# A change to a kernel

A Trainium2 kernel in raw Bass. Each change is traced through the code before it is run; then its result is given, and at the end why.

## The inputs

From the reference program:

~~~python
D_MODEL = 1024
BATCH = 1
SEQ = 256
DEPTH = 2
N_MIXERS = 4
RMS_EPS = 1e-6
LN_EPS = 1e-5
MLA_HEADS = 16
MLA_Q_RANK = 384
MLA_KV_RANK = 256
MLA_NOPE = 64
MLA_ROPE = 32
MLA_V = 64
ROPE_BASE = 10000.0
Q_BLOCK = 128
LRU_WIDTH = D_MODEL
LRU_HEADS = 8
LRU_HEAD_DIM = LRU_WIDTH // LRU_HEADS
CONV_WIDTH = 4
LRU_C = 8.0
POOL_WINDOWS = (2, 4, 8, 16)
POOL_GROUP = D_MODEL // len(POOL_WINDOWS)
GMLP_WIDTH = D_MODEL
GMLP_GROUPS = 4
GMLP_GROUP_DIM = GMLP_WIDTH // GMLP_GROUPS
GMLP_CHUNK = 128
D_FF = 3584
N_EXPERTS = 8
TOP_K = 2
MOE_BLOCK = 256
kernel_name = "hybrid_interleaved_mla_rglru_pool_gmlp_moe"
~~~

The reference program's inputs, by name, type and shape:

~~~text
x: float32 [1, 256, 1024]
positions: int32 [1, 256]
norm_mix: float32 [2, 1024]
norm_ffn: float32 [2, 1024]
norm_final: float32 [1024]
mla_w_in: float32 [1, 1024, 672]
mla_q_norm: float32 [1, 384]
mla_kv_norm: float32 [1, 256]
mla_w_uq: float32 [1, 384, 1536]
mla_w_ukv: float32 [1, 256, 2048]
mla_w_o: float32 [1, 1024, 1024]
lru_w_in: float32 [1, 1024, 2048]
lru_conv_w: float32 [1, 4, 1024]
lru_conv_b: float32 [1, 1024]
lru_w_a: float32 [1, 8, 128, 128]
lru_b_a: float32 [1, 1024]
lru_w_x: float32 [1, 8, 128, 128]
lru_b_x: float32 [1, 1024]
lru_lam: float32 [1, 1024]
lru_w_out: float32 [1, 1024, 1024]
pool_w_grp: float32 [0, 4, 256, 256]
pool_scale: float32 [0, 1024]
gmlp_w_in: float32 [0, 1024, 2048]
gmlp_ln_g: float32 [0, 1024]
gmlp_ln_b: float32 [0, 1024]
gmlp_w_s: float32 [0, 4, 128, 128]
gmlp_b_s: float32 [0, 4, 128]
gmlp_w_out: float32 [0, 1024, 1024]
ffn_w_gate: float32 [1, 1024, 3584]
ffn_w_up: float32 [1, 1024, 3584]
ffn_w_down: float32 [1, 3584, 1024]
moe_w_router: float32 [1, 1024, 8]
moe_w_gate: float32 [1, 8, 1024, 3584]
moe_w_up: float32 [1, 8, 1024, 3584]
moe_w_down: float32 [1, 8, 3584, 1024]
~~~

## The kernel

This version passes the check below. Parts that the changes do not touch are left out, as marked.

~~~python
from contextlib import ExitStack
import numpy as np
import concourse.bass as bass
from concourse import mybir
F32 = mybir.dt.float32
F32R = mybir.dt.float32r
BF16 = mybir.dt.bfloat16
I32 = mybir.dt.int32
ALU = mybir.AluOpType
ACT = mybir.ActivationFunctionType
AX = mybir.AxisListType.X
P = 128
BANK = 512
# ... lines 14 to 16 left out
def trunk(nc, x, positions, norm_mix, norm_ffn, norm_final, mla_w_in, mla_q_norm, mla_kv_norm,
# ... lines 18 to 20 left out
    T, D = x.shape[1], x.shape[2]
    TT, KT = T // P, D // P
# ... lines 23 to 26 left out
    HEADS, V = 16, 64
    NOPE = V
    QK = NOPE + ROPE
    SCALE = float(QK) ** -0.5
    F = ffn_w_gate.shape[2]
    E = moe_w_router.shape[2]
    STEPS = F // BANK
    BLOCKS = 3
    SLOT_TOKENS = 32 * BLOCKS
    SLOTS = 6
    RING = 14
    UNIT = 2048
    CONV = lru_conv_w.shape[1]
    assert T == 256 and D == 1024 and F % BANK == 0 and LAT == 672
    with ExitStack() as ctx:
        def sb(stack, name, shape, dt):
            return stack.enter_context(nc.sbuf_tensor(name, shape, dt))
        def sem(name):
            return ctx.enter_context(nc.semaphore(name))
        raw = sb(ctx, "raw", [P, SLOTS, UNIT], F32)
# ... lines 47 to 49 left out
        par = sb(ctx, "par", [P, 64], F32)
# ... lines 51 to 58 left out
        psum = ctx.enter_context(nc.psum_tensor("psum", [P, 8, BANK], F32))
        with ExitStack() as split:
# ... lines 61 to 70 left out
            with ExitStack() as s:
                gain_ffn = sb(s, "gain_ffn", [P, D], F32)
                xn_ffn = sb(s, "xn_ffn", [P, TT, D], F32)
                xTh_ffn = sb(s, "xTh_ffn", [P, KT, T], F32R)
                xTl_ffn = sb(s, "xTl_ffn", [P, KT, T], F32R)
                hid_f = sb(s, "hid_f", [P, TT, BANK], F32)
                hTh_f = sb(s, "hTh_f", [P, TT, 4, P], F32R)
                hTl_f = sb(s, "hTl_f", [P, TT, 4, P], F32R)
            with ExitStack() as s:
                gain_lru = sb(s, "gain_lru", [P, 2 * D], F32)
                xn_lru = sb(s, "xn_lru", [P, TT, D], F32)
                xTh_lru = sb(s, "xTh_lru", [P, KT, T], F32R)
# ... lines 83 to 101 stand in the diff
            hT = sb(s, "hT", [P, 3, 4, SLOT_TOKENS], F32)
            hid = sb(s, "hid", [SLOT_TOKENS, BANK], F32)
            onehot = sb(s, "onehot", [P, TT, SLOT_TOKENS], F32)
            onehot_T = sb(s, "onehot_T", [SLOT_TOKENS, T], F32)
            before = sb(s, "before", [P, P], F32)
# ... lines 107 to 131 left out
        decay = gain_lru.rearrange("p (c t) -> p c t", t=T)
        drive = x_br[:, :, CONV - 1:]
        CB, BA, LAM = 32, 40, 56
        states = xn_lru.rearrange("p a (c t) -> p (a c) t", t=T)
        landed = [sem(f"landed{n}") for n in range(SLOTS)]
        hi_done = [sem(f"hi_done{n}") for n in range(SLOTS)]
        lo_done = [sem(f"lo_done{n}") for n in range(SLOTS)]
        used = [sem(f"used{n}") for n in range(SLOTS)]
# ... lines 140 to 145 stand in the diff
            return n % SLOTS, LRU_BASE + n // SLOTS + 1
        x_in = [sem(f"x_in{t}") for t in range(TT)]
        x_again = sem("x_again")
        gain_lat = sem("gain_lat")
        wx_landed = sem("wx_landed")
# ... lines 151 to 153 left out
        mult_in = sem("mult_in")
        mult_ready = sem("mult_ready")
# ... lines 156 to 203 left out
        pads = sem("pads")
# ... lines 205 to 207 left out
        xbr_copied = sem("xbr_copied")
        gate_ps = sem("gate_ps")
        gate_copied = sem("gate_copied")
        xc_ready = sem("xc_ready")
        xc_hi = sem("xc_hi")
# ... lines 213 to 225 stand in the diff
        xT_moe_v = sem("xT_moe_v")
        logit_ps = sem("logit_ps")
        top_diff = sem("top_diff")
        top_exp = sem("top_exp")
        mask_ready = sem("mask_ready")
        rank_ps = sem("rank_ps")
        plan_ready = sem("plan_ready")
        m_landed = landed + [sem(f"m_landed{n}") for n in range(SLOTS, RING)]
        m_used = used + [sem(f"m_used{n}") for n in range(SLOTS, RING)]
# ... lines 235 to 262 left out
        L_X, L_AX, L_G, L_OUT = 0, 4, 5, 9
# ... lines 264 to 273 left out
        def unit(t, s, b):
            return t[:, s, 0:UNIT // b * b].rearrange("p (a b) -> p a b", b=b)
        def load(sp, use, src):
            s, n = use
            if not isinstance(n, int) or n > 1:
                sp.wait_ge(lo_done[s], n - 1)
            a, b = src.shape[1], src.shape[2]
            dst = raw[:, s, 0:a * b].rearrange("p (a b) -> p a b", b=b)
            sp.dma_start(dst, src).then_inc(landed[s], 16)
        def split_hi(act, use, width=UNIT):
            s, n = use
            act.wait_ge(landed[s], n * 16)
            if not isinstance(n, int) or n > 1:
                act.wait_ge(used[s], n - 1)
            act.activation(w_hi[:, s, 0:width], raw[:, s, 0:width], ACT.Copy).then_inc(hi_done[s], 1)
        def split_lo(eng, use, width=UNIT):
            s, n = use
            eng.wait_ge(hi_done[s], n)
            eng.tensor_tensor(w_lo[:, s, 0:width], raw[:, s, 0:width], w_hi[:, s, 0:width].bitcast(F32),
                              ALU.subtract).then_inc(lo_done[s], 1)
# ... lines 294 to 296 left out
        def product(pe, out_ap, terms, start=True, stop=True, marks=(), units=()):
            marks, units = dict(marks), dict(units)
            for n, (sh, sl, mh, ml) in enumerate(terms):
                if n in units:
                    ready(pe, units[n])
                first, last = start and n == 0, stop and n == len(terms) - 1
                lone = dict(skip_group_check=True) if not (start and stop) else {}
                pe.matmul(out_ap, sh, mh, start=first, stop=False, **lone)
                pe.matmul(out_ap, sh, ml, start=False, stop=False, **lone)
                mm = pe.matmul(out_ap, sl, mh, start=False, stop=last, **lone)
                if n in marks:
                    mm.then_inc(marks[n], 1)
        def transpose_tokens(pe, phase, src):
            for t in range(TT):
                pe.wait_ge(xn_ready, TT * phase + t + 1)
                for h in range(2):
                    for a in range(4):
                        kt = 4 * h + a
                        mm = pe.transpose(psum[:, 2 * t + h, a * P:(a + 1) * P],
                                          src[:, t, kt * P:(kt + 1) * P], ident[:])
                    mm.then_inc(xT_ps, 1)
        def xT_high(act, phase, dst):
            for t in range(TT):
                for h in range(2):
                    act.wait_ge(xT_ps, 4 * phase + 2 * t + h + 1)
                    act.activation(dst[:, 4 * h:4 * h + 4, t * P:(t + 1) * P],
                                   psum[:, 2 * t + h].rearrange("p (a b) -> p a b", b=P),
                                   ACT.Copy).then_inc(xT_hi, 1)
        def xT_low(dve, phase, dst, high):
            for t in range(TT):
                for h in range(2):
                    dve.wait_ge(xT_hi, 4 * phase + 2 * t + h + 1)
                    area = (slice(None), slice(4 * h, 4 * h + 4), slice(t * P, (t + 1) * P))
                    dve.tensor_tensor(dst[area], psum[:, 2 * t + h].rearrange("p (a b) -> p a b", b=P),
                                      high[area].bitcast(F32), ALU.subtract).then_inc(xT_lo, 1)
# ... lines 332 to 346 left out
        def done(eng, n, j, u):
            s, lap = place(j, u)
            eng.wait_ge(m_used[s], laps(s, n, lap + 1))
        BANK_G, BANK_U, BANK_Y, BANK_T = 0, 1, (2, 3), (4, 5)
        MAIN_BANKS = [6, 7, 2, 3, 0, 1]
        QUARTERS = [slice(32 * n, 32 * (n + 1)) for n in range(4)]
        SLOT_ROWS = slice(0, SLOT_TOKENS)
        ITEMS = [(b, d) for d in range(2) for b in range(BLOCKS)]
        H_BUF = [0, 1, 0, 1, 0, 1, 2]
# ... lines 356 to 358 left out
        def _(sp):
            for t in range(TT):
                sp.dma_start(res[:, t, :], x[0, t * P:(t + 1) * P, :]).then_inc(x_in[t], 16)
# ... lines 362 to 365 left out
            sp.wait_ge(heads_over, 1)
            sp.dma_start(res[:], x[0].rearrange("(t p) d -> p t d", p=P)).then_inc(x_again, 16)
# ... lines 368 to 370 left out
            for n in range(len(lru_units)):
                s, c = lru_use(n)
                if n != L_AX:
                    load(sp, (s, c), lru_units[n])
                    continue
                sp.wait_ge(lo_done[s], c - 1)
                half = UNIT // 2
                sp.dma_start(raw[:, s, 0:half].rearrange("p (h j) -> p h j", j=P),
                             lru_w_a[0].rearrange("h i j -> i h j")).then_inc(landed[s], 16)
                sp.dma_start(raw[:, s, half:UNIT].rearrange("p (h j) -> p h j", j=P),
                             lru_w_x[0].rearrange("h i j -> i h j")).then_inc(wx_landed, 16)
            def expert_units(n, e, first, last):
                for at in range(first, last):
# ... lines 384 to 393 stand in the diff
                    sp.dma_start(ring(s).rearrange("p (a b) -> p a b", b=src.shape[2]), src).then_inc(m_landed[s], 16)
            def pass_units(n0):
                with sp.Fori(0, E - 1) as e:
                    expert_units(n0 + e, e, RING, len(UNITS))
# ... lines 398 to 401 left out
            sp.wait_ge(plan_ready, 1)
            n_pass = sp.value_load(n_pass_i[0:1, 0:1], min_val=1, max_val=3)
# ... lines 404 to 407 left out
            for t in range(TT):
                sp.wait_ge(out_ready, t + 1)
                sp.dma_start(out[0, t * P:(t + 1) * P, :], xn_out[:, t, :]).then_inc(stored, 16)
            sp.wait_ge(stored, 16 * TT)
        @block.gpsimd
        def _(pool):
            links = [0]
            def link(ins):
                links[0] += 1
                ins.then_inc(pool_link, 1)
                pool.wait_ge(pool_link, links[0])
# ... lines 419 to 435 left out
            roots = [0]
            def inverse_roots(at, width):
                roots[0] += 1
                pool.wait_ge(var_ready, roots[0])
# ... lines 440 to 485 left out
            token_roots()
            with pool.Fori(0, STEPS) as i:
                split_lo(pool, (SLOTS - 1, i + FFN_BASE + 1))
            pool.wait_ge(xn_ready, 2 * TT)
# ... lines 490 to 498 stand in the diff
            pool.memset(ones[:], 1.0).then_inc(moe_const, 1)
            pool.memset(before[:], 1.0).then_inc(moe_const, 1)
            pool.wait_ge(moe_const, 2)
            pool.affine_select(out=before[:], in_=before[:], compare_op=ALU.is_gt, fill=0.0, base=0,
# ... lines 503 to 511 left out
        def _(act):
            def copy(dst, src):
                return act.activation(dst, src, ACT.Copy)
# ... lines 515 to 521 left out
            for t in range(TT):
                for b, (c0, c1) in enumerate([(0, BANK), (BANK, LAT)]):
                    if t == TT - 1 and b == 1:
                        act.wait_ge(used[mla_use(W_UQ - 1)[0]], 1)
                    else:
                        act.wait_ge(lat_ps, 2 * t + b + 1)
                    copy(latent[:, t, c0:c1], psum[:, 4 + 2 * t + b, 0:c1 - c0]).then_inc(lat_ready, 1)
# ... lines 529 to 535 left out
            for t in range(TT):
                for b in range(3):
                    if t == TT - 1 and b == 2:
                        act.wait_ge(used[mla_use(W_UKV - 1)[0]], mla_use(W_UKV - 1)[1])
# ... lines 540 to 545 left out
            for t in range(TT):
                for b in (0, 1):
                    act.wait_ge(kv_ps, 4 * t + b + 1)
                    src = psum[:, KV_BANKS[t][b]].rearrange("p (h c) -> p h c", h=4)
                    copy(k[:, t, 4 * b:4 * b + 4, 0:NOPE], src[:, :, 0:NOPE]).then_inc(kv_copied_a, 1)
# ... lines 551 to 554 left out
            def qk_copy(h):
                act.wait_ge(qkT_ps, h + 1)
                copy(qkT[0:QK, h % 2, :], psum[0:QK, h % 2, :]).then_inc(qkT_ready, 1)
            def exps(h):
                act.wait_ge(max_ready, h + 1)
                b = h % 2
                for r, (c0, c1) in enumerate([(0, P), (P, 3 * P)]):
                    act.activation(probs[:, b, c0:c1], probs[:, b, c0:c1], ACT.Exp, scale=SCALE,
                                   bias=nmx[:, 2 * b + r:2 * b + r + 1],
                                   accum_out=tot[:, 2 * b + r:2 * b + r + 1]).then_inc(exp_ready, 1)
            def pT_copy(h):
                act.wait_ge(probsT_ps, h + 1)
                copy(probs_T[:, h % 2, :], psum[:, 4 + h % 2, 0:3 * P]).then_inc(probsT_ready, 1)
            def o_high(g):
                act.wait_ge(o_ps, g + 1)
                copy(xTh_mla[:, g, :], psum[:, 6 + g % 2, 0:T]).then_inc(o_hi, 1)
# ... lines 571 to 582 left out
            act.activation(sp_t[:, 0], sp_t[:, 1], ACT.Exp, scale=-1.0).then_inc(sp_exp, 1)
# ... lines 584 to 586 left out
            with act.Fori(0, STEPS) as i:
                split_hi(act, (4, i + FFN_BASE + 1))
                act.wait_ge(fg_ps, i + 1)
                act.activation(hid_f[:, 0], psum[:, 0], ACT.Tanh, scale=0.5).then_inc(f_tanh, 1)
                split_hi(act, (5, i + FFN_BASE + 1))
                act.wait_ge(used[1], i + FFN_BASE + 1)
                act.activation(hid_f[:, 1], psum[:, 2], ACT.Tanh, scale=0.5).then_inc(f_tanh, 1)
                for t in range(TT):
                    act.wait_ge(fT_ps, i * TT + t + 1)
                    copy(hTh_f[:, t], psum[:, 2 * t].rearrange("p (a b) -> p a b", b=P)).then_inc(fT_hi, 1)
                    for s in (2 * t, 2 * t + 1):
                        split_hi(act, (s, i + FFN_BASE + 2))
            s_ax = lru_use(L_AX)
            act.wait_ge(wx_landed, 16)
            split_hi(act, s_ax)
            xT_high(act, 2, xTh_lru)
            split_hi(act, lru_use(L_G))
            def x_copy(c):
                s, n = lru_use(L_X + c // 2)
                if c % 2 == 0:
                    act.wait_ge(xbr_ps, c // 2 + 1)
# ... lines 608 to 613 stand in the diff
                    act.wait_ge(ri_ps, c - 1)
                copy(xch[:, c % 2], states[:, c]).then_inc(xc_hi, 1)
            def sigmoids(c):
                if c < KT - 1:
                    act.wait_ge(ri_ps, c + 1)
                else:
                    act.wait_ge(used[s_ax[0]], s_ax[1])
# ... lines 621 to 626 stand in the diff
                    act.wait_ge(gate_ps, c // 2 + 1)
# ... lines 628 to 665 stand in the diff
                     psum[:, 2 * t].rearrange("p (a b) -> p a b", b=P)).then_inc(xT_moe_a, 1)
            act.wait_ge(top_diff, 1)
            act.activation(rs[:, 3], rs[:, 2], ACT.Exp).then_inc(top_exp, 1)
            act.wait_ge(plan_ready, 1)
            n_pass = act.value_load(n_pass_i[0:1, 0:1], min_val=1, max_val=3)
            def xg_copy_a(n):
                act.wait_ge(xg_ps, 2 * n + 1)
                copy(xg[:, 0:4, :], psum[:, BANK_T[0], 0:4 * SLOT_TOKENS].rearrange("p (a b) -> p a b", b=SLOT_TOKENS)
# ... lines 674 to 683 left out
            def tanh(n, j):
                done(act, n, j, 1)
                act.activation(hid[:], psum[SLOT_ROWS, BANK_G], ACT.Tanh, scale=0.5).then_inc(m_tanh, 1)
# ... lines 687 to 705 left out
        def _(pe):
# ... lines 707 to 709 left out
            for t in range(TT):
# ... lines 711 to 714 left out
                for b, (c0, c1) in enumerate([(0, BANK), (BANK, LAT)]):
                    terms, marks, units = [], {}, {}
                    last = t == TT - 1 and b == 1
# ... lines 718 to 731 left out
            for t in range(TT):
                pe.wait_ge(c_ready, 2 * (t + 1))
                for b, n in enumerate([4, 1]):
                    for a in range(n):
                        col = (4 * b + a) * P
                        mm = pe.transpose(psum[:, 2 * t + b, a * P:(a + 1) * P],
                                          latent[:, t, col:col + P], ident[:])
                    mm.then_inc(c_ps, 1)
            def up_projection(first, tiles, k0, banks, done):
                for t in range(TT):
                    pe.wait_ge(c_lo_s, 2 * (t + 1))
                    for b, bank in enumerate(banks[t]):
                        terms, marks, units = [], {}, {}
                        last = t == TT - 1 and b == len(banks[t]) - 1
# ... lines 746 to 768 left out
            def transpose_qk(h):
                if h >= 2:
                    pe.wait_ge(qkT_ready, h - 1)
                for n, src in enumerate([q[:, 0, h], q[:, 1, h], k[:, 0, h], k[:, 1, h]]):
                    mm = pe.transpose(psum[0:QK, h % 2, n * P:(n + 1) * P], src, ident[:])
                mm.then_inc(qkT_ps, 1)
# ... lines 775 to 782 left out
            def transpose_probs(h):
# ... lines 784 to 786 left out
                for n in range(3):
                    mm = pe.transpose(psum[:, 4 + h % 2, n * P:(n + 1) * P],
                                      probs[:, h % 2, n * P:(n + 1) * P], ident[:])
                mm.then_inc(probsT_ps, 1)
            def values(h):
# ... lines 792 to 798 left out
                mm = pe.matmul(psum[r:r + V, 6 + g % 2, P:T], v[:, 1, h * V:(h + 1) * V], p_[:, T:3 * P],
                               start=False, stop=True)
                if h % 2 == 1:
                    mm.then_inc(o_ps, 1)
# ... lines 803 to 805 left out
            for i in range(HEADS + 4):
                if 0 <= i - 3 < HEADS:
                    transpose_probs(i - 3)
                if 0 <= i - 4:
                    values(i - 4)
                if 0 <= i - 1 < HEADS:
# ... lines 812 to 818 stand in the diff
                        last = t == TT - 1 and b == 1
                        for a in range(KT):
                            s = use(first + a // 2)[0]
                            if t == 0 and b == 0 and a % 2 == 0:
                                units[a] = use(first + a // 2)
                            tok, cols = slice(t * P, (t + 1) * P), slice(b * BANK, (b + 1) * BANK)
                            terms.append((hT[:, a, tok], lT[:, a, tok], unit(w_hi, s, D)[:, a % 2, cols],
                                          unit(w_lo, s, D)[:, a % 2, cols]))
                            if last and a % 2 == 1:
# ... lines 828 to 840 stand in the diff
            transpose_tokens(pe, 1, xn_ffn)
            pe.wait_ge(xT_lo, 8)
            for b in range(4):
                pe.matmul(psum[:, 4 + b, 0:P], zeros[:], zeros[:], start=True, stop=False, skip_group_check=True)
            with pe.Fori(0, STEPS) as i:
                def half_layer(w, t, bank, marks):
                    units = {4 * h: (2 * w + h, i + FFN_BASE + 1) for h in range(2)} if t == 0 else {}
                    tok = slice(t * P, (t + 1) * P)
                    product(pe, psum[:, bank], [
                        (xTh_ffn[:, a, tok], xTl_ffn[:, a, tok], unit(w_hi, 2 * w + a // 4, BANK)[:, a % 4],
                         unit(w_lo, 2 * w + a // 4, BANK)[:, a % 4]) for a in range(KT)], marks=marks, units=units)
                def transpose_hidden(t):
                    pe.wait_ge(f_hid, i * TT + (t + 1))
                    for a in range(4):
                        mm = pe.transpose(psum[:, 2 * t, a * P:(a + 1) * P], hid_f[:, t, a * P:(a + 1) * P], ident[:])
                    mm.then_inc(fT_ps, 1)
                def down(t, b, marks):
                    units = {2 * h: (4 + h, i + FFN_BASE + 1) for h in range(2)} if t == 0 and b == 0 else {}
# ... lines 859 to 877 left out
            def channels(first, c, bank, done):
                s, n = lru_use(first + c // 2)
                if c % 2 == 0:
                    ready(pe, (s, n))
                cols = slice((c % 2) * P, (c % 2 + 1) * P)
                product(pe, psum[:, bank, 0:T], [
                    (unit(w_hi, s, 256)[:, a, cols], unit(w_lo, s, 256)[:, a, cols], xTh_lru[:, a], xTl_lru[:, a])
                    for a in range(KT)], marks={KT - 1: done if c % 2 == 0 else used[s]})
            def gates_of(c):
                s, n = lru_use(L_AX)
                if c == 0:
                    ready(pe, (s, n))
                if c >= 2:
                    pe.wait_ge(ri_ready, 2 * c - 2)
                pe.wait_ge(xc_lo, c + 1)
                for g in range(2):
                    wg_hi = unit(w_hi, s, P)[:, g * KT + c]
                    wg_lo = unit(w_lo, s, P)[:, g * KT + c]
# ... lines 896 to 915 stand in the diff
            pe.wait_ge(wr_in, 16)
            for t in range(TT):
                for a in range(KT):
                    for rows_q in QUARTERS:
                        c0 = t * P + rows_q.start
                        mm = pe.matmul(psum[rows_q, 4 + t, 0:E], xT_moe[:, a, c0:c0 + 32], wr[:, a], start=a == 0,
                                       stop=a == KT - 1, tile_position=(0, rows_q.start))
                mm.then_inc(logit_ps, 1)
# ... lines 924 to 933 left out
            def tile(rows_q, bank, cols, stationary, moving, start, stop):
                return pe.matmul(psum[rows_q, bank, cols], stationary, moving, start=start, stop=stop,
                                 tile_position=(0, rows_q.start), skip_group_check=True)
            def gather(n):
                pe.wait_ge(onehot_ready, n * 2 + 2)
                for a in range(KT):
                    cols = slice((a % 4) * SLOT_TOKENS, (a % 4 + 1) * SLOT_TOKENS)
                    for t in range(TT):
                        for rows_q in QUARTERS:
                            c0 = a * P + rows_q.start
                            mm = tile(rows_q, BANK_T[a // 4], cols, xn_moe[:, t, c0:c0 + 32], onehot[:, t],
                                      start=t == 0, stop=t == TT - 1)
                    if a % 4 == 3:
                        mm.then_inc(xg_ps, 1)
            def combine(i):
                t, d = i // 2, i % 2
                for rows_q in QUARTERS:
                    c0 = t * P + rows_q.start
                    mm = tile(rows_q, BANK_T[1], slice(0, BANK), onehot_T[:, c0:c0 + 32], y_sum[:, d * BANK:(d + 1) * BANK],
                              start=True, stop=True)
                mm.then_inc(comb_ps, 1)
# ... lines 955 to 958 left out
            def down_side(j, a, d, start, stop=False):
                for b in range(BLOCKS):
                    mm = tile(QUARTERS[b], BANK_Y[d], slice(0, BANK), hT[:, H_BUF[j], a, QUARTERS[b]],
# ... lines 962 to 966 left out
            def expert(n, first=False, last=False):
# ... lines 968 to 970 left out
                for j in range(STEPS):
# ... lines 972 to 974 left out
                    for r in range(18):
# ... lines 976 to 989 left out
                        if r < 16:
# ... lines 991 to 994 left out
                            for b in range(BLOCKS):
                                mm = tile(QUARTERS[b], (BANK_G, BANK_U)[w], slice(0, BANK), xg[:, a, QUARTERS[b]],
                                          weights(j, u, BANK)[:, a % 4], start=a == 0, stop=a == KT - 1)
                            if a % 4 == 3:
                                mm.then_inc(m_used[place(j, u)[0]], 1)
                        elif has_p:
# ... lines 1001 to 1005 left out
                            mm = down_side(pj, 3, d, start=pj == 0, stop=pj == STEPS - 1)
                            if d == 1 and pj == STEPS - 1:
                                mm.then_inc(side_ps, 1)
                        if r < 6 and has_q:
                            mm = down_main(qj, 2, r, start=False, stop=qj == STEPS - 1)
# ... lines 1011 to 1014 left out
                        if r >= 6 and has_p:
# ... lines 1016 to 1018 left out
                            mm = down_main(pj, a, i, start=pj == 0 and a == 0)
                            if r == 17:
                                mm.then_inc(m_used[place(pj, 4)[0]], 1)
            def last_down(n):
                step, j = n * STEPS, STEPS - 1
                for i in range(6):
                    mm = down_main(j - 1, 2, i, start=False)
# ... lines 1026 to 1029 left out
                for i, (a, d) in enumerate([(a, d) for a in (0, 1, 3) for d in range(2)]):
                    mm = down_side(j, a, d, start=False, stop=a == 3)
# ... lines 1032 to 1035 left out
                    mm = down_main(j, 2, i, start=False, stop=True)
# ... lines 1037 to 1054 left out
        def _(dve):
            links = [0]
            var_count = [0]
            def link(ins):
                links[0] += 1
                ins.then_inc(link_s, 1)
                dve.wait_ge(link_s, links[0])
                return ins
# ... lines 1063 to 1129 left out
            for t in range(TT):
                for b, n in enumerate([4, 1]):
                    dve.wait_ge(c_hi_s, 2 * t + b + 1)
                    area = (slice(None), slice(4 * b, 4 * b + n), slice(t * P, (t + 1) * P))
                    dve.tensor_tensor(c_lo[area], psum[:, 2 * t + b, 0:n * P].rearrange("p (a b) -> p a b", b=P),
                                      c_hi[area].bitcast(F32), ALU.subtract).then_inc(c_lo_s, 1)
# ... lines 1136 to 1139 left out
            for t in range(TT):
                for b in (2, 3):
                    if t == TT - 1 and b == 3:
                        dve.wait_ge(used[mla_use(W_O - 1)[0]], mla_use(W_O - 1)[1])
# ... lines 1144 to 1169 left out
            def o_low(g):
                dve.wait_ge(o_hi, g + 1)
                dve.tensor_tensor(xTl_mla[:, g, :], psum[:, 6 + g % 2, 0:T], xTh_mla[:, g, :].bitcast(F32),
                                  ALU.subtract).then_inc(o_lo, 1)
# ... lines 1174 to 1182 left out
            def add_projection(t, done, last_use):
                for b in range(2):
                    if t == TT - 1 and b == 1:
                        dve.wait_ge(used[last_use[0]], last_use[1])
                    else:
                        dve.wait_ge(done, 2 * t + b + 1)
# ... lines 1189 to 1192 left out
            dve.scalar_tensor_tensor(out=sp_t[:, 1], in0=par[:, LAM:LAM + KT], scalar=-1.0,
                                     in1=par[:, LAM:LAM + KT], op0=ALU.mult, op1=ALU.max).then_inc(sp_in, 1)
            link(dve.tensor_scalar(sp_t[:, 2], par[:, LAM:LAM + KT], -1.0, 0.0, ALU.mult, ALU.max))
            dve.wait_ge(sp_exp, 1)
            link(dve.tensor_scalar(sp_t[:, 3], sp_t[:, 0], 2.0, None, ALU.add))
            link(dve.reciprocal(sp_t[:, 3], sp_t[:, 3]))
            link(dve.tensor_tensor(sp_t[:, 3], sp_t[:, 0], sp_t[:, 3], ALU.mult))
            link(dve.tensor_tensor(sp_t[:, 4], sp_t[:, 3], sp_t[:, 3], ALU.mult))
            link(dve.memset(sp_t[:, 5], 0.0))
            for n in range(9, 0, -1):
                link(dve.scalar_tensor_tensor(out=sp_t[:, 5], in0=sp_t[:, 5], scalar=1.0 / (2 * n + 1),
                                              in1=sp_t[:, 4], op0=ALU.add, op1=ALU.mult))
            link(dve.scalar_tensor_tensor(out=sp_t[:, 5], in0=sp_t[:, 5], scalar=1.0, in1=sp_t[:, 3],
                                          op0=ALU.add, op1=ALU.mult))
# ... lines 1207 to 1219 stand in the diff
                                         op0=ALU.add, op1=ALU.mult).then_inc(f_mid, 1)
            def f_times_up(i, t):
                dve.wait_ge(f_mid, i * TT + (t + 1))
                if t == 0:
                    dve.wait_ge(fu_ps, i + 1)
                else:
                    dve.wait_ge(used[3], i + FFN_BASE + 1)
                dve.scalar_tensor_tensor(out=hid_f[:, t], in0=hid_f[:, t], scalar=0.5, in1=psum[:, 2 * t + 1],
                                         op0=ALU.mult, op1=ALU.mult).then_inc(f_hid, 1)
            def f_hT_low(i, t):
                dve.wait_ge(fT_hi, i * TT + (t + 1))
# ... lines 1231 to 1237 stand in the diff
                f_hT_low(i, 0)
                split_lo(dve, (0, i + FFN_BASE + 2))
# ... lines 1240 to 1247 stand in the diff
                else:
                    dve.wait_ge(used[5], FFN_BASE + STEPS)
                for b in range(2):
                    r = res[:, t, b * BANK:(b + 1) * BANK]
                    link(dve.tensor_tensor(r, r, psum[:, 4 + 2 * t + b], ALU.add))
# ... lines 1253 to 1263 stand in the diff
                                                   op0=ALU.mult, op1=ALU.add)
                    if w < CONV - 1:
                        link(ins)
                ins.then_inc(xc_ready, 1)
            def xc_low(c):
# ... lines 1269 to 1300 stand in the diff
                    dve.wait_ge(gelu_ready, 1)
# ... lines 1302 to 1312 stand in the diff
            for t in range(TT):
                dve.wait_ge(xT_ps, 4 * 3 + 2 * t + 2)
                dve.tensor_copy(xT_moe[:, 4:8, t * P:(t + 1) * P],
                                psum[:, 2 * t + 1].rearrange("p (a b) -> p a b", b=P)).then_inc(xT_moe_v, 1)
# ... lines 1317 to 1334 left out
            dve.tensor_tensor(rs[:, 2], rs[:, 1], rs[:, 0], ALU.subtract).then_inc(top_diff, 1)
            dve.tensor_tensor(rt[:, 6], rt[:, 2], rt[:, 4], ALU.add).then_inc(mask_ready, 1)
# ... lines 1337 to 1350 left out
            dve.scalar_tensor_tensor(out=n_pass_i[:], in0=rs[0:1, 6, 0:1], scalar=2 * FULL, in1=rs[0:1, 6, 1:2],
                                     op0=ALU.is_gt, op1=ALU.add).then_inc(plan_ready, 1)
# ... lines 1353 to 1363 left out
            def silu(step):
                dve.wait_ge(m_tanh, step + 1)
                dve.scalar_tensor_tensor(out=hid[:], in0=hid[:], scalar=1.0, in1=psum[SLOT_ROWS, BANK_G],
                                         op0=ALU.add, op1=ALU.mult).then_inc(m_mid, 1)
# ... lines 1368 to 1388 left out
            def sums(n):
                dve.wait_ge(main_ready, n * 6 + 6)
                dve.wait_ge(side_ps, n + 1)
                for d in range(2):
                    cols = slice(d * BANK, (d + 1) * BANK)
                    dve.tensor_tensor(y_sum[:, cols], y_main[:, cols], psum[SLOT_ROWS, BANK_Y[d]],
                                      ALU.add).then_inc(y_ready_m, 1)
            def add_result(n, e, i):
# ... lines 1397 to 1399 left out
                dve.scalar_tensor_tensor(out=r, in0=psum[:, BANK_T[1]], scalar=gates[:, t, bass.ds(e, 1)],
                                         in1=r, op0=ALU.mult, op1=ALU.add).then_inc(added, 1)
# ... lines 1402 to 1457 left out
~~~

## The check

Each version is built for the chip and then run in the instruction-level simulator with its race detector on. The run must end, and the outputs must be finite and agree with the reference within bounds. A version can fail by a data race, a semaphore race, a deadlock, NaN or inf, wrong values, a read of memory that it has not written, or a refusal by the build. The simulator fills memory that was never written with NaN and refuses most reads of bytes that still belong to an earlier tile.

## Change 1, to the kernel above

~~~diff
--- before.py
+++ after.py
@@ -83,19 +83,19 @@
                 xTl_lru = sb(s, "xTl_lru", [P, KT, T], F32R)
                 gate_br = sb(s, "gate_br", [P, KT, T], F32)
                 x_br = sb(s, "x_br", [P, KT, CONV - 1 + T], F32)
+                with ExitStack() as s2:
+                    a_sq = sb(s2, "a_sq", [P, KT // 2, T], F32)
                 xch = sb(s, "xch", [P, 2, T], F32R)
                 xcl = sb(s, "xcl", [P, 2, T], F32R)
-                a_sq = sb(s, "a_sq", [P, T], F32)
                 sp_t = sb(s, "sp_t", [P, 8, KT], F32)
         with ExitStack() as s:
             raw_more = sb(s, "raw_more", [P, 2 * SLOTS, UNIT], F32)
             xn_moe = sb(s, "xn_moe", [P, TT, D], F32)
+            with ExitStack() as s2:
+                xT_moe = sb(s2, "xT_moe", [P, KT, T], F32)
+            xn_out = sb(s, "xn_out", [P, TT, D], F32)
             gain_moe = sb(s, "gain_moe", [P, D], F32)
             gain_out = sb(s, "gain_out", [P, D], F32)
-            with ExitStack() as s2:
-                xT_moe = sb(s2, "xT_moe", [P, KT, T], F32)
-            with ExitStack() as s2:
-                xn_out = sb(s2, "xn_out", [P, TT, D], F32)
             y_main = sb(s, "y_main", [SLOT_TOKENS, D], F32)
             y_sum = sb(s, "y_sum", [SLOT_TOKENS, D], F32)
             xg = sb(s, "xg", [P, KT, SLOT_TOKENS], F32)
@@ -140,6 +140,7 @@
         FFN_BASE = 2
         LRU_BASE = FFN_BASE + STEPS
         MOE_BASE = [LRU_BASE + (13 - s + SLOTS - 1) // SLOTS for s in range(SLOTS)]
+        SPLIT_USES = [LRU_BASE + (9 - s + SLOTS - 1) // SLOTS for s in range(SLOTS)]
         def mla_use(n):
             return n % SLOTS, n // SLOTS + 1
         def lru_use(n):
@@ -213,13 +214,12 @@
         xc_lo = sem("xc_lo")
         ri_ps = sem("ri_ps")
         ri_ready = sem("ri_ready")
-        log_a = sem("log_a")
+        tap_ready = sem("tap_ready")
+        drive_ready = sem("drive_ready")
         a_ready = sem("a_ready")
         state_ready = sem("state_ready")
         gelu_ready = sem("gelu_ready")
         y_ready = sem("y_ready")
-        yT_hi = sem("yT_hi")
-        yT_lo = sem("yT_lo")
         out_ps = sem("out_ps")
         wr_in = sem("wr_in")
         xT_moe_a = sem("xT_moe_a")
@@ -384,10 +384,12 @@
                     j, u = UNITS[at]
                     s, lap = place(j, u)
                     if isinstance(n, int) and n * LAPS + lap == 0:
-                        if s < SLOTS:
+                        if s < SLOTS and MOE_BASE[s] > SPLIT_USES[s]:
+                            sp.wait_ge(used[s], MOE_BASE[s])
+                        elif s < SLOTS:
                             sp.wait_ge(lo_done[s], MOE_BASE[s])
                         else:
-                            sp.wait_ge(used[(s - SLOTS) % SLOTS], MOE_BASE[(s - SLOTS) % SLOTS])
+                            sp.wait_ge(used[s % SLOTS], SPLIT_USES[s % SLOTS])
                     else:
                         sp.wait_ge(m_used[s], laps(s, n, lap))
                     src = moe_v[u // 2][e, u % 2, j]
@@ -490,9 +492,7 @@
             gain(3, gain_lru[:, 0:D], norm_mix[1])
             pool.memset(x_br[:, :, 0:CONV - 1], 0.0).then_inc(pads, 1)
             token_roots()
-            for n in [L_AX] + [L_G + i for i in range(4)] + [L_OUT + i for i in range(4)]:
-                split_lo(pool, lru_use(n))
-            pool.wait_ge(yT_lo, 2)
+            pool.wait_ge(y_ready, 2)
             gain(4, gain_moe[:], norm_ffn[1])
             gain(5, gain_out[:], norm_final)
             pool.dma_start(wr[:], moe_w_router[0].rearrange("(k p) e -> p k e", p=P)).then_inc(wr_in, 16)
@@ -608,6 +608,11 @@
                 else:
                     act.wait_ge(used[s], n)
                 copy(x_br[:, c, CONV - 1:], psum[:, c % 2, 0:T]).then_inc(xbr_copied, 1)
+                if c == 0:
+                    act.wait_ge(pads, 1)
+                act.wait_ge(xbr_copied, c + 1)
+                act.activation(states[:, c], x_br[:, c, 0:T], ACT.Identity, scale=par[:, c:c + 1],
+                               bias=par[:, CB + c:CB + c + 1]).then_inc(tap_ready, 1)
             def xc_high(c):
                 act.wait_ge(xc_ready, c + 1)
                 if c > 1:
@@ -621,6 +626,13 @@
                 for g, dst in enumerate([decay[:, c], drive[:, c]]):
                     act.activation(dst, psum[:, 2 + c % 2, g * T:(g + 1) * T], ACT.Sigmoid,
                                    bias=par[:, BA + g * KT + c:BA + g * KT + c + 1]).then_inc(ri_ready, 1)
+            def tanhs(h):
+                for c in range(4 * h, 4 * h + 4):
+                    act.wait_ge(drive_ready, c + 1)
+                    act.activation(states[:, c], decay[:, c], ACT.Tanh, scale=sp_t[:, 1, c:c + 1]).then_inc(a_ready, 1)
+            def decays(h):
+                for c in range(4 * h, 4 * h + 4):
+                    act.activation(decay[:, c], decay[:, c], ACT.Exp, scale=sp_t[:, 7, c:c + 1]).then_inc(a_ready, 1)
             def gate_out(c, func):
                 s, n = lru_use(L_G + c // 2)
                 if c % 2 == 0:
@@ -628,38 +640,41 @@
                 else:
                     act.wait_ge(used[s], n)
                 act.activation(gate_br[:, c, :], psum[:, 4 + c % 4, 0:T], func).then_inc(gate_copied, 1)
-            SPLITS = {2: L_G + 1, 4: L_G + 2, 6: L_G + 3, 8: L_OUT, 9: L_OUT + 1, 10: L_OUT + 2}
-            for i in range(KT + 3):
-                if i < KT:
-                    x_copy(i)
-                if 0 <= i - 1 < KT:
-                    xc_high(i - 1)
-                if 0 <= i - 3 < KT:
-                    sigmoids(i - 3)
+            def roots(h):
+                act.wait_ge(mult_in, h + 1)
+                act.activation(states[:, 4 * h:4 * h + 4], states[:, 4 * h:4 * h + 4],
+                               ACT.Sqrt).then_inc(mult_ready, 1)
+            SPLITS = {3: L_G + 1, 5: L_G + 2, 7: L_G + 3}
+            for i in range(KT):
+                x_copy(i)
+                if 0 <= i - 2:
+                    xc_high(i - 2)
+                if 0 <= i - 4:
+                    sigmoids(i - 4)
                 if i in SPLITS:
                     split_hi(act, lru_use(SPLITS[i]))
+            xc_high(KT - 2)
+            sigmoids(4)
+            xc_high(KT - 1)
+            sigmoids(5)
+            tanhs(0)
+            gate_out(0, ACT.Copy)
+            sigmoids(6)
+            gate_out(1, ACT.Copy)
+            sigmoids(7)
+            gate_out(2, ACT.Copy)
+            decays(0)
+            gate_out(3, ACT.Copy)
+            tanhs(1)
+            decays(1)
             for h in range(2):
-                s4 = slice(4 * h, 4 * h + 4)
-                act.wait_ge(log_a, 4 * h + 4)
-                act.activation(states[:, s4], decay[:, s4], ACT.Tanh, scale=-1.0).then_inc(a_ready, 1)
-                act.activation(decay[:, s4], decay[:, s4], ACT.Exp).then_inc(a_ready, 1)
-            for c in range(4):
-                gate_out(c, ACT.Copy)
-            for h in range(2):
-                act.wait_ge(mult_in, 4 * h + 4)
-                act.activation(states[:, 4 * h:4 * h + 4], states[:, 4 * h:4 * h + 4],
-                               ACT.Sqrt).then_inc(mult_ready, 1)
-            gate_out(4, ACT.Gelu_apprx_tanh)
+                roots(h)
             act.wait_ge(gate_copied, 4)
             act.activation(gate_br[:, 0:4], gate_br[:, 0:4], ACT.Gelu_apprx_tanh).then_inc(gelu_ready, 1)
+            gate_out(4, ACT.Gelu_apprx_tanh)
             gate_out(5, ACT.Gelu_apprx_tanh)
-            split_hi(act, lru_use(L_OUT + 3))
             gate_out(6, ACT.Gelu_apprx_tanh)
             gate_out(7, ACT.Gelu_apprx_tanh)
-            act.wait_ge(y_ready, 1)
-            copy(xTh_lru[:, 0:4, :], states[:, 0:4, :]).then_inc(yT_hi, 1)
-            act.wait_ge(y_ready, 2)
-            copy(xTh_lru[:, 4:8, :], states[:, 4:8, :]).then_inc(yT_hi, 1)
             for t in range(TT):
                 act.wait_ge(xT_ps, 4 * 3 + 2 * t + 1)
                 copy(xT_moe[:, 0:4, t * P:(t + 1) * P],
@@ -812,7 +827,7 @@
                     scores(i - 1)
                 if i < HEADS:
                     transpose_qk(i)
-            def out_projection(use, first, hT, lT, done, rest=None):
+            def out_projection(use, first, hT, lT, done):
                 for t in range(TT):
                     for b in range(2):
                         terms, marks, units = [], {}, {}
@@ -828,13 +843,7 @@
                                 marks[a] = used[s]
                         if not last:
                             marks[KT - 1] = done
-                        if t == 0 and b == 0 and rest is not None:
-                            product(pe, psum[:, 0], terms[0:4], stop=False, units={0: units[0], 2: units[2]})
-                            pe.wait_ge(*rest)
-                            product(pe, psum[:, 0], terms[4:8], start=False, marks={3: done},
-                                    units={0: units[4], 2: units[6]})
-                        else:
-                            product(pe, psum[:, 2 * t + b], terms, marks=marks, units=units)
+                        product(pe, psum[:, 2 * t + b], terms, marks=marks, units=units)
             pe.wait_ge(o_lo, HEADS // 2)
             pe.wait_ge(probsT_ready, HEADS)
             out_projection(mla_use, W_O, xTh_mla, xTl_mla, proj_ps)
@@ -896,20 +905,38 @@
                     product(pe, psum[:, 2 + c % 2, g * T:(g + 1) * T],
                             [(wg_hi, wg_lo, xch[:, c % 2], xcl[:, c % 2])],
                             marks={} if g == 0 else {0: ri_ps if c < KT - 1 else used[s]})
-            for i in range(KT + 2):
+            for i in range(2 * KT):
                 if i < KT:
                     if i >= 2:
                         pe.wait_ge(xbr_copied, i - 1)
                     channels(L_X, i, i % 2, xbr_ps)
-                if i >= 2:
-                    gates_of(i - 2)
-            for c in range(KT):
-                if c >= 4:
-                    pe.wait_ge(gate_copied, c - 3)
-                channels(L_G, c, 4 + c % 4, gate_ps)
-            pe.wait_ge(yT_lo, 1)
+                else:
+                    c = i - KT
+                    if c >= 4:
+                        pe.wait_ge(gate_copied, c - 3)
+                    channels(L_G, c, 4 + c % 4, gate_ps)
+                if 0 <= i - 3 < KT:
+                    gates_of(i - 3)
             pe.wait_ge(ri_ready, 2 * KT)
-            out_projection(lru_use, L_OUT, xTh_lru, xTl_lru, out_ps, rest=(yT_lo, 2))
+            for h in range(2):
+                pe.wait_ge(y_ready, h + 1)
+                for t in range(TT):
+                    for b in range(2):
+                        last = t == TT - 1 and b == 1
+                        for a in range(4 * h, 4 * h + 4):
+                            s, n = lru_use(L_OUT + a // 2)
+                            if t == 0 and b == 0 and a % 2 == 0:
+                                pe.wait_ge(landed[s], n * 16)
+                            for rows_q in QUARTERS:
+                                c0 = t * P + rows_q.start
+                                mm = pe.matmul(psum[rows_q, 2 * t + b], states[:, a, c0:c0 + 32],
+                                               unit(raw, s, D)[:, a % 2, b * BANK:(b + 1) * BANK], start=a == 0,
+                                               stop=a == KT - 1, tile_position=(0, rows_q.start),
+                                               skip_group_check=True)
+                            if last and a % 2 == 1:
+                                mm.then_inc(used[s], 1)
+                        if h == 1 and not last:
+                            mm.then_inc(out_ps, 1)
             transpose_tokens(pe, 3, xn_moe)
             pe.wait_ge(xT_moe_a, TT)
             pe.wait_ge(xT_moe_v, TT)
@@ -1207,13 +1234,12 @@
             link(dve.scalar_tensor_tensor(out=sp_t[:, 6], in0=sp_t[:, 5], scalar=2.0, in1=sp_t[:, 2],
                                           op0=ALU.mult, op1=ALU.add))
             link(dve.tensor_scalar(sp_t[:, 7], sp_t[:, 6], -8.0, None, ALU.mult))
+            link(dve.tensor_scalar(sp_t[:, 1], sp_t[:, 6], 8.0, None, ALU.mult))
             dve.wait_ge(x_again, 16)
             for t in range(TT):
                 add_projection(t, proj_ps, mla_use(W_O + 3))
                 norm(t, xn_ffn, gain_ffn, gain_in[2])
             xT_low(dve, 1, xTl_ffn, xTh_ffn)
-            for s in (2, 3):
-                split_lo(dve, (s, FFN_BASE + 1))
             def f_silu(i, t):
                 dve.wait_ge(f_tanh, i * TT + (t + 1))
                 dve.scalar_tensor_tensor(out=hid_f[:, t], in0=hid_f[:, t], scalar=1.0, in1=psum[:, 2 * t],
@@ -1231,7 +1257,8 @@
                 dve.tensor_tensor(hTl_f[:, t], psum[:, 2 * t].rearrange("p (a b) -> p a b", b=P),
                                   hTh_f[:, t].bitcast(F32), ALU.subtract).then_inc(fT_lo, 1)
             with dve.Fori(0, STEPS) as i:
-                split_lo(dve, (4, i + FFN_BASE + 1))
+                for s in (2, 3, 4):
+                    split_lo(dve, (s, i + FFN_BASE + 1))
                 f_silu(i, 0)
                 f_times_up(i, 0)
                 f_silu(i, 1)
@@ -1240,8 +1267,6 @@
                 f_times_up(i, 1)
                 split_lo(dve, (1, i + FFN_BASE + 2))
                 f_hT_low(i, 1)
-                for s in (2, 3):
-                    split_lo(dve, (s, i + FFN_BASE + 2))
             for t in range(TT):
                 if t == 0:
                     dve.wait_ge(fd_ps, STEPS)
@@ -1253,11 +1278,7 @@
                 norm(t, xn_lru, gain_lru[:, 0:D], gain_in[3])
             xT_low(dve, 2, xTl_lru, xTh_lru)
             def conv(c):
-                dve.wait_ge(xbr_copied, c + 1)
-                if c == 0:
-                    dve.wait_ge(pads, 1)
-                link(dve.tensor_scalar(states[:, c], x_br[:, c, 0:T], par[:, c:c + 1], par[:, CB + c:CB + c + 1],
-                                       ALU.mult, ALU.add))
+                dve.wait_ge(tap_ready, c + 1)
                 for w in range(1, CONV):
                     ins = dve.scalar_tensor_tensor(out=states[:, c], in0=x_br[:, c, w:w + T],
                                                    scalar=par[:, w * KT + c:w * KT + c + 1], in1=states[:, c],
@@ -1269,32 +1290,25 @@
                 dve.wait_ge(xc_hi, c + 1)
                 dve.tensor_tensor(xcl[:, c % 2], states[:, c], xch[:, c % 2].bitcast(F32),
                                   ALU.subtract).then_inc(xc_lo, 1)
-            def drive_and_log(c):
+            def driven(c):
                 dve.wait_ge(ri_ready, 2 * c + 2)
-                link(dve.tensor_tensor(drive[:, c], drive[:, c], states[:, c], ALU.mult))
-                dve.tensor_scalar(decay[:, c], decay[:, c], sp_t[:, 7, c:c + 1], None,
-                                  ALU.mult).then_inc(log_a, 1)
-            for i in range(KT + 3):
-                if i < KT:
-                    conv(i)
-                if 0 <= i - 1 < KT:
-                    xc_low(i - 1)
-                if 0 <= i - 3 < KT:
-                    drive_and_log(i - 3)
-            for c in range(KT):
-                dve.wait_ge(a_ready, 2 * (c // 4 + 1))
-                link(dve.tensor_tensor(a_sq[:], decay[:, c], decay[:, c], ALU.mult))
-                dve.scalar_tensor_tensor(out=states[:, c], in0=a_sq[:], scalar=1.0, in1=states[:, c],
+                dve.tensor_tensor(drive[:, c], drive[:, c], states[:, c], ALU.mult).then_inc(drive_ready, 1)
+            def multiplier(h):
+                s4 = slice(4 * h, 4 * h + 4)
+                dve.wait_ge(a_ready, 8 * h + 8)
+                if h > 0:
+                    dve.wait_ge(mult_in, h)
+                link(dve.tensor_tensor(a_sq[:], decay[:, s4], decay[:, s4], ALU.mult))
+                dve.scalar_tensor_tensor(out=states[:, s4], in0=a_sq[:], scalar=1.0, in1=states[:, s4],
                                          op0=ALU.add, op1=ALU.mult).then_inc(mult_in, 1)
-                dve.wait_ge(mult_in, c + 1)
-            for h in range(2):
+            def recurrence(h):
                 s4 = slice(4 * h, 4 * h + 4)
                 dve.wait_ge(mult_ready, h + 1)
                 link(dve.tensor_tensor(drive[:, s4], drive[:, s4], states[:, s4], ALU.mult))
                 for c in range(4 * h, 4 * h + 4):
                     dve.tensor_tensor_scan(states[:, c], decay[:, c], drive[:, c], 0.0, ALU.mult,
                                            ALU.add).then_inc(state_ready, 1)
-            for h in range(2):
+            def gated(h):
                 s4 = slice(4 * h, 4 * h + 4)
                 dve.wait_ge(state_ready, 4 * h + 4)
                 if h == 0:
@@ -1302,11 +1316,28 @@
                 else:
                     dve.wait_ge(gate_copied, KT)
                 dve.tensor_tensor(states[:, s4], states[:, s4], gate_br[:, s4], ALU.mult).then_inc(y_ready, 1)
-            for h in range(2):
-                s4 = slice(4 * h, 4 * h + 4)
-                dve.wait_ge(yT_hi, h + 1)
-                dve.tensor_tensor(xTl_lru[:, s4], states[:, s4], xTh_lru[:, s4].bitcast(F32),
-                                  ALU.subtract).then_inc(yT_lo, 1)
+            for n in (L_X + 2, L_X + 3, L_AX):
+                split_lo(dve, lru_use(n))
+            SPLITS = {2: L_G, 5: L_G + 1, 7: L_G + 2}
+            for i in range(KT):
+                conv(i)
+                if 0 <= i - 1:
+                    xc_low(i - 1)
+                if 0 <= i - 4:
+                    driven(i - 4)
+                if i in SPLITS:
+                    split_lo(dve, lru_use(SPLITS[i]))
+            xc_low(KT - 1)
+            driven(4)
+            split_lo(dve, lru_use(L_G + 3))
+            for c in range(5, KT):
+                driven(c)
+            multiplier(0)
+            multiplier(1)
+            recurrence(0)
+            gated(0)
+            recurrence(1)
+            gated(1)
             for t in range(TT):
                 add_projection(t, out_ps, lru_use(L_OUT + 3))
                 norm(t, xn_moe, gain_moe, gain_in[4])
~~~

### Trace

1. Hunks in order.
- Allocation: `a_sq` grows to [P,4,T] in a scope closed before `xch`, `xcl`; `sp_t` moves; `xT_moe`, `xn_out` move ahead of the gains.
- `SPLIT_USES` is added.
- Semaphores: `log_a`, `yT_hi`, `yT_lo` go; `tap_ready`, `drive_ready` come.
- SP: first MoE ring loads wait differently.
- Pool: its LRU low splits go; it waits `y_ready` 2.
- ACT: first conv tap, `tanhs`, `decays`, `roots`, a new order.
- `out_projection` loses `rest`.
- PE: gate channels interleave with gates; the LRU output product becomes fp32 column tiles from `raw` and `states`, banks 0-3.
- DVE: `sp_t[:, 1]` is rewritten, low splits move, LRU work is reordered.

2. Offsets, assuming the LRU and MoE tails start together after 96 KiB (w_hi, w_lo; those lines are left out). LRU: gain_lru 0, xn_lru 8192, xTh 16384, xTl 24576, gate_br 32768, x_br 40960 to 49248 (8·259·4), a_sq 49248 to 53344, xch 49248, xcl 51296, sp_t 53344. Old `sp_t` was at 54368, so this tail shrinks by 1 KiB. MoE: xn_moe 0, xT_moe and xn_out 8192, gain_moe 16384, gain_out 20480, y_main 24576, y_sum 28672, xg 32768, `before` 44288 to 44800. That side grows 8 KiB; the old LRU tail reached 54624. The unseen MoE buffers prevent an exact total, but about 9.8 KB of room stands.

3. Does `a_sq` overwrite live `xch`/`xcl`? `multiplier(0)` waits `a_ready` 8: four `tanhs(0)`, then four `decays(0)`. On ACT, `decays(0)` stands after `sigmoids(7)`, which waits `used[s_ax[0]]`, marked by the last matmul of `gates_of(7)`. The PSUM page states that matmuls complete in program order and ACT is strict FIFO, so every PE read is over. `multiplier(1)` rewrites `a_sq` only after `wait_ge(mult_in, h)`. That wait closes it.

4. Is `sp_t` in place? `sp_t[:, 1]` becomes +8·softplus after `sp_exp` was waited, so ACT's earlier read is done. `link` makes DVE wait before the later `drive_ready` that ACT waits. The value tanh(8·sp·r) equals the old tanh(-log a), and exp(sp_t[7]·r) equals the old decay. Its address drops 1 KiB toward the MLA buffers, whose lines are left out. FFN needs only 40 KiB, so it does not reach there.

5. The first tap. ACT copies x_br[c], waits `pads` at c=0, waits its own `xbr_copied` c+1, then writes states[c] with scale and bias as [P,1] operands. That is a legal ACTIVATE form. states aliases xn_lru; PE's transposes of it precede `xbr_ps` 1. `conv` waits `tap_ready` c+1, and `link` covers w=1 and 2. ACT's view of `par` follows DVE's use through the earlier `sp_in`; the load waits are left out.

6. Does the new interleave deadlock? PE runs X0, X1, X2, X3+gates0, X4+gates1, up to X7+gates4, then G0+gates5, G1+gates6, G2+gates7, G3 to G7.
- Start: ACT i=2 does x_copy(2) and xc_high(0) after conv(0); DVE i=1 then does xc_low(0). gates0 gets `xc_lo` 1 and L_AX's low half, split before the DVE loop.
- Middle: x_copy(6) needs X6, behind gates2: `ri_ready` 2 from ACT i=4 and `xc_lo` 3 from DVE i=3, fed by xc_high(2) at ACT i=4. All are earlier.
- Tail: xc_high(7) wants `ri_ps` 6, gates5 after G0. L_G was split low at DVE i=2; `xc_lo` 6 is DVE i=6; `ri_ready` 8 is ACT i=7. tanhs(0) wants `drive_ready` 4, driven(3) at DVE i=7. sigmoids(6) follows gates6: `ri_ready` 10, `xc_lo` 7. sigmoids(7) follows gates7: `ri_ready` 12, `xc_lo` 8.
- G4 waits `gate_copied` 1 and L_G+2's split at DVE i=7; G6 waits L_G+3, split after driven(4). gate_out(3) and the rest follow. No cycle.

7. Low splits. In FFN the DVE order stays (2,3,4 at the head of the next trip), except the final pair, L_X+2 and L_X+3, which now follow xT_low(2). X4 and X6 wait for them harmlessly. SP's unit 8 waits `lo_done[2]`, satisfied there; unit 9 waits `lo_done[3]`. Unit 12 in slot 0 waits `lo_done[0]` at LRU_BASE+2, unit 6's split at DVE i=5. No load waits on an L_OUT split that is now absent: slots 3, 4, 5 wait LRU_BASE+1.

8. MoE ring. Units 0-8 give SPLIT_USES minus LRU_BASE = 2,2,2,1,1,1; units 0-12 give MOE_BASE minus LRU_BASE = 3,2,2,2,2,2. Slots 0,3,4,5 therefore wait `used`, after the raw weights are consumed; slots 1,2 wait `lo_done`, both raw readers finished. Slots 6-13 overlay w_hi 0-5 and w_lo 0-1 (by the former wait; `ring` is left out), and s%6 selects the matching `used`. L_OUT no longer touches those.

9. Halves. `mult_in` now counts halves and `roots(h)` waits h+1. `tanhs` overwrites states[c] only after `drive_ready` c+1, and driven(c) was its last DVE reader. `multiplier(1)` waits 16. DVE gated(0) waits `gelu_ready`, which ACT reaches after roots(1); roots(1) needs `mult_in` 2, issued before recurrence(0). gated(1) waits `gate_copied` 8. No cycle.

10. Output product. Stationary states[:, a, 32 tokens], moving raw [128,512], output [32,512] at tile_position (0, start): fp32, one bank, quadrant equal to the column tile. Each bank holds its own group across h=0 and h=1; `start` is only at a=0, and the PSUM page says clearing is per bank and quadrant, so the four open banks and four quadrants do not disturb one another. `landed[s]` n·16 guards raw; `y_ready` h+1 guards states. DVE meanwhile writes states[4:8] only. Bank readers are finished by `ri_ready` 16 and `y_ready` 1. `out_ps` gets 3 increments and the fourth is `used[0]` LRU_BASE+3, exactly what `add_projection` waits.

11. Does pool write too early? gain_moe and gain_out overlay xTh_lru; `before` overlays x_br. `y_ready` 2 follows `gate_copied` 8, so G7's PE reads are over, and `state_ready` 8, so the scans are over. states, still read by PE, is overlaid by xT_moe, written only after `xT_ps` of phase 3, behind the product on PE. xn_out comes after the router consumed xT_moe.

12. No fault is found. The riskiest new access is `a_sq` over `xch`/`xcl`, closed by the `used[s_ax[0]]` wait ahead of `decays(0)`; next is the gain write over xTh_lru, closed by `pool.wait_ge(y_ready, 2)`. Residual doubt lies in the left-out MLA layout near `sp_t` and the unseen MoE buffers. The forecast is that the version should pass.

Verdict before the run: it passes the check (chance of passing: 83 in 100).

### Result

The version passed the check. It also gave the right result on a Trainium2 chip.

## Why change 1 passed

A near version failed with a data race:

~~~text
RaceCondition: Single-core race (core 0)
WRITE(gain_moe) without proper synchronization with prior op READ(xn_lru) which is PE instruction #2047, but this WRITE is only synchronized with PE instructions through #2030. The current op is SDMA packets on SWDGE queue 0 (qPoolDynamic) engines 0,1,2,3,4,5,6,7,8,9,10,11,12,13,14,15 (#11 on engine 0).
Prior Instruction I-3018 :  PE Matmult out=[dt.float32@psum_set+512:[[4096, 32], [1, 512]]] in=[dt.float32@raw_set+6656:[[12288, 128], [1, 512]], dt.float32@xn_lru_set:[[2048, 128], [1, 32]]] start_tensor_calc=True stop_tensor_calc=False tile_size=(128, 32) tile_position=(0, 0) 
[cut]
~~~

From that version to this one:

~~~diff
--- before.py
+++ after.py
@@ -92,10 +92,9 @@
             raw_more = sb(s, "raw_more", [P, 2 * SLOTS, UNIT], F32)
             xn_moe = sb(s, "xn_moe", [P, TT, D], F32)
+            with ExitStack() as s2:
+                xT_moe = sb(s2, "xT_moe", [P, KT, T], F32)
+            xn_out = sb(s, "xn_out", [P, TT, D], F32)
             gain_moe = sb(s, "gain_moe", [P, D], F32)
             gain_out = sb(s, "gain_out", [P, D], F32)
-            with ExitStack() as s2:
-                xT_moe = sb(s2, "xT_moe", [P, KT, T], F32)
-            with ExitStack() as s2:
-                xn_out = sb(s2, "xn_out", [P, TT, D], F32)
             y_main = sb(s, "y_main", [SLOT_TOKENS, D], F32)
             y_sum = sb(s, "y_sum", [SLOT_TOKENS, D], F32)
~~~

The place that could most easily have broken is pool's gain loads. After `pool.wait_ge(y_ready, 2)` pool loads `gain_moe` and `gain_out`, but `y_ready` comes from DVE's gated product. It says nothing about PE's new output product, which takes `states` (the memory of `xn_lru`) as its stationary operand. No line orders those PE reads before the gain loads, so only the layout keeps them apart.

Counted from the start of each tail, `xn_lru` is 8192 to 16384. In the near version `gain_moe` was 8192 to 12288 and `gain_out` 12288 to 16384. The message shows that pair: WRITE(gain_moe) against the PE Matmult reading `xn_lru` with a `raw` operand.

Here `xT_moe` and `xn_out` take 8192 to 16384 and the gains 16384 to 24576, over `xTh_lru`. Its last readers are the gate channels. `y_ready` 2 follows `dve.wait_ge(gate_copied, KT)`, hence their completed matmuls. `xT_moe` is written only after `xT_ps` of phase 3, whose transposes follow the product on PE; the PSUM page says matmuls complete in program order.

Rule, from the code and message: a wait protects only reads that its increment follows.

The trace in hindsight. The forecast was right. Steps 2 and 11 decided it: the recounted offsets put the gains over `xTh_lru` and `xT_moe` over `states`. Step 10's "DVE meanwhile writes states[4:8] only" is false: `recurrence(1)` also writes `drive[:, s4]`, which PE does not read. Step 12 puts `a_sq` first as riskiest, although the near run failed at the gain writes it ranked next. Steps 2, 4, 5, 8 and 11 rested partly on left-out lines: the tail starts, the MLA layout, the `par` load waits, `ring`, and the final norm's waits. The pass settles those doubts for this build, and the chip gave the right result.

To carry over. When a matmul begins to read a buffer directly, check each later overlay of those bytes: a wait on the engine that produced the data does not cover PE's reads unless its increment follows their completion, so place there only a tensor whose writers wait on PE's completion, directly or through another engine.
